# A change to a kernel

A Trainium2 kernel in Tile. Each change is traced through the code before it is run; then its result is given, and at the end why.

## The inputs

From the reference program:

~~~python
D_MODEL = 1024
BATCH = 1
SEQ = 256
DEPTH = 1
D_MIX = D_MODEL
HG_WIDTH = D_MIX // 2
HG_DK = 128
HG_DV = 128
HG_HEADS = HG_WIDTH // HG_DV
HG_CHUNK = 64
NSA_WIDTH = D_MIX - HG_WIDTH
NSA_DH = 64
NSA_HEADS = NSA_WIDTH // NSA_DH
NSA_KV_HEADS = 2
NSA_GROUP = NSA_HEADS // NSA_KV_HEADS
CMP_LEN = 32
CMP_STRIDE = 16
SLC_LEN = 64
SLC_TOPK = 16
WIN = 512
Q_BLOCK = 128
PLE_DIM = 256
PEER_HEADS = 8
PEER_NKEYS = 128
PEER_N = PEER_NKEYS * PEER_NKEYS
PEER_DKEY = 256
PEER_TOPK = 16
PEER_TOKEN_BLOCK = 128
EPS = 1e-6
KV_WIDTH = NSA_KV_HEADS * NSA_DH
SPLIT_SIZES = (HG_WIDTH, HG_WIDTH, HG_WIDTH, HG_WIDTH, NSA_WIDTH,
               KV_WIDTH, KV_WIDTH, KV_WIDTH, KV_WIDTH, KV_WIDTH, KV_WIDTH, 3 * NSA_HEADS)
SPLIT_POINTS = tuple(int(v) for v in np.cumsum(SPLIT_SIZES)[:-1])
D_IN = int(sum(SPLIT_SIZES))
DEPTH_2 = 2
SB_HEADS = 8
SB_HEAD_DIM = 64
SB_WIDTH = SB_HEADS * SB_HEAD_DIM
RET_HEADS = 4
RET_HEAD_DIM = 128
RET_WIDTH = RET_HEADS * RET_HEAD_DIM
def setup_inputs(seed=0):
    out = dict(first_inputs(seed))
    for name, value in second_inputs(seed + 1).items():
        if name != "x":
            out[name + "_2"] = value
    return out
def setup_inputs(seed=0):
    import zlib
    import numpy as np
    out = dict(_drawn_inputs(seed))
    spreads = {}
    factors = {'hg_lb_logits': 4.315,
     'hg_out_norm': 3.004,
     'nsa_q_norm': 2.741,
     'nsa_k_norm': 2.976,
     'ple_gate_norm': 8.0,
     'sb_q_gain_2': 8.0,
     'sb_k_gain_2': 8.0,
     'ret_out_gain_2': 7.243,
     'gla_b_alpha_2': 3.708,
     'gla_out_gain_2': 7.808,
     'ffn_norm_g_2': 3.412,
     'ffn_conv_b_2': 8.0}
    for name, (base, spread) in spreads.items():
        noise = np.random.default_rng([zlib.crc32(name.encode()), seed]).standard_normal(out[name].shape)
        drawn = base * np.exp(spread * noise) if base else spread * noise
        out[name] = __import__('jax').numpy.asarray(drawn.astype(out[name].dtype))
    for name, factor in factors.items():
        out[name] = (out[name] * factor).astype(out[name].dtype)
    return out
~~~

## The kernel

This version passes the check below. Parts that the changes do not touch are left out, as marked.

~~~python
import itertools
import math
from contextlib import ExitStack
import numpy as np
import concourse.bass as bass
import concourse.tile as tile
from concourse import mybir
F32 = mybir.dt.float32
F32R = mybir.dt.float32r
BF16 = mybir.dt.bfloat16
F16 = mybir.dt.float16
U32 = mybir.dt.uint32
# ... lines 13 to 15 left out
P = 128
T = 256
D = 1024
KT = 8
# ... lines 20 to 27 left out
for _n, _w in (("mix_norm", 8), ("out1", 8), ("ffn_norm", 8), ("ple_norm", 8), ("mix_g0", 8), ("mix_g1", 8),
               ("ffn_g0", 8), ("ffn_g1", 8), ("out_even", 8), ("out_odd", 8), ("nsa_q", 1), ("nsa_k", 3),
# ... lines 30 to 33 left out
CST = ["ident", "iota", "seg_ref", "seg_cum", "seg_rest", "after", "before", "ones"]
WSCALE = 2.0 ** 14
AHEAD = 3
class Kern:
    def __init__(self, ctx, nc, tc, A):
        self.nc, self.tc, self.A = nc, tc, A
# ... lines 40 to 43 left out
        self.xs = pool("xs")
# ... lines 45 to 48 left out
    def consts(self):
        nc, A = self.nc, self.A
# ... lines 51 to 54 left out
        for g in range(2):
            for th in range(2):
                cs = slice(g * 512, (g + 1) * 512)
                (nc.scalar if g else nc.sync).dma_start(self.h[:, th, cs], A["x"][:, th, cs])
# ... lines 59 to 65 left out
    def log_exp_tables(self):
        with ExitStack() as es:
            if self.last_act is not None:
# ... lines 69 to 81 left out
    def ps(self):
        return self.smp.tile([P, 512], F32, name="sm", tag="sm")
    def wload(self, src, cols=1024, lo_eng=None):
        self.ahead(AHEAD)
# ... lines 86 to 88 left out
    def ahead(self, n):
        while len(self.early) < n and self.feed:
            self.early.append(self.wload_now(*self.feed.pop(0)))
# ... lines 92 to 100 left out
    def load_early(self):
        A = self.A
        first = {"mix1": lambda: [A["w_in_m"][0, i] for i in range(2)], "peer": lambda: [A["peer_wq"][i] for i in range(2)],
                 "ple": lambda: [A["ple_proj"][i] for i in range(2)], "even": lambda: [A["even_in"][0, i] for i in range(2)],
                 "ffn0": lambda: [A["ffn_up"][0, 0, i] for i in range(2)], "ffn1": lambda: [A["ffn_up"][1, 0, i] for i in range(2)],
                 "odd": lambda: [A["odd_ga"], A["odd_in"][0, 0]]}
        if self.stage is not None:
            self.early = [self.wload_now(w, w.shape[-1], eng) for w, eng in zip(first[self.stage](), (self.nc.gpsimd, None))]
    def mm3(self, ps, a, b, start, stop):
        mm = self.nc.tensor.matmul
        mm(ps, a[0], b[0], start=start, stop=False)
        mm(ps, a[1], b[0], start=False, stop=False)
        mm(ps, a[0], b[1], start=False, stop=stop)
    def mm_chunk(self, accs, xs, w, ks, ncol, first, last, kb0=0):
        xh, xl = xs
        wh, wl = w
        for th in range(2):
            ts = slice(th * P, (th + 1) * P)
            for kk, k in enumerate(ks):
                cs = slice((kb0 + kk) * ncol, (kb0 + kk + 1) * ncol)
                self.mm3(accs[th], (xh[:, k, ts], xl[:, k, ts]), (wh[:, cs], wl[:, cs]),
                         first and kk == 0, last and kk == len(ks) - 1)
    def lin_m(self, xs, chunks, kbs, ncol, ahead_of_last=None):
        accs = [self.accum()[:, :ncol] for _ in range(2)]
        k = 0
        for c, (src, kb) in enumerate(zip(chunks, kbs)):
            w = self.wload(src, kb * ncol)
            if c == len(chunks) - 1 and ahead_of_last is not None:
                ahead_of_last()
            self.mm_chunk(accs, xs, w, range(k, k + kb), ncol, c == 0, c == len(chunks) - 1)
            k += kb
            self.tick()
        return accs
    def defer(self, chunks, fn):
        self.deferred.append([chunks, fn])
    def spread(self, gen, rate=1.0):
        self.spreading.append([gen, rate, 0.0])
    def tick(self):
        for d in self.deferred:
            d[0] -= 1
        ready = [d for d in self.deferred if d[0] <= 0]
        self.deferred = [d for d in self.deferred if d[0] > 0]
        for d in ready:
            d[1]()
        for g in list(self.spreading):
            g[2] += g[1]
            while g[2] >= 1.0:
                g[2] -= 1.0
                if next(g[0], self) is self:
                    self.spreading.remove(g)
                    break
    def flush(self):
        while self.deferred:
            self.tick()
# ... lines 155 to 160 stand in the diff
    def lin_s(self, xs, src, ps):
        self.lin_s_k(xs, self.wload(src), ps, range(KT))
    def lin_s_k(self, xs, w, ps, ks):
        xh, xl = xs
        wh, wl = w
        mm = self.nc.tensor.matmul
        for k in ks:
            cs = slice(k * P, (k + 1) * P)
            mm(ps, wh[:, cs], xh[:, k, :], start=k == 0, stop=False)
            mm(ps, wh[:, cs], xl[:, k, :], start=False, stop=False)
            mm(ps, wl[:, cs], xh[:, k, :], start=False, stop=k == KT - 1)
    def lin_s_pair(self, xs, srcs, pss):
        ws = [self.wload(src) for src in srcs]
        for ks in (range(4), range(4, 8)):
            for w, ps in zip(ws, pss):
                self.lin_s_k(xs, w, ps, ks)
    def new_xs(self):
        return [self.xs.tile([P, KT, T], F32R, name=n, tag=n) for n in ("xh", "xl")]
    def split(self, xs, k, ts, ps, gain):
        nc = self.nc
        xh, xl = xs[0][:, k, ts], xs[1][:, k, ts]
        if gain is None:
            nc.scalar.activation(xh, ps, AF.Copy)
            nc.vector.tensor_tensor(xl, ps, xh.bitcast(F32), op=ALU.subtract)
        else:
            g = self.v(gain, k)
            return [nc.scalar.activation(xh, ps, AF.Identity, scale=g),
                    nc.vector.scalar_tensor_tensor(xl, ps, g, xh.bitcast(F32), op0=ALU.mult, op1=ALU.subtract)]
    def diag(self, r, th):
        dg = self.small.tile([P, P], F32, name="diag", tag="diag", bufs=1)
        self.nc.vector.tensor_scalar(dg, self.c["ident"], r[:, th:th + 1], None, op0=ALU.mult)
        return dg
    def entry(self, g):
        nc = self.nc
        if self.next is None:
# ... lines 196 to 199 left out
        for k in range(4 * g, 4 * g + 4):
            ps = self.ps()
            for th in range(2):
                nc.tensor.transpose(ps[:, th * P:(th + 1) * P], self.h[:, th, k * P:(k + 1) * P], self.c["ident"])
            last = self.split(self.nx, k, slice(0, T), ps[:, :T], self.next)
# ... lines 205 to 213 left out
            nc.vector.tensor_tensor(s2, ss[:, :, 0], ss[:, :, 1], op=ALU.add)
            nc.vector.tensor_scalar(s2, s2, 1.0 / D, EPS, op0=ALU.mult, op1=ALU.add)
            nc.gpsimd.tensor_tensor(r, s2, self.mhalf.to_broadcast([P, 2]), op=ALU.pow)
            nc.vector.tensor_scalar(n, r, -1.0, None, op0=ALU.mult)
            self.rs = [r[:, th:th + 1] for th in range(2)]
            self.nrs = [n[:, th:th + 1] for th in range(2)]
            self.r2 = r
    def leave(self, th, g):
        if self.next is None:
            cs = slice(g * 512, (g + 1) * 512)
            self.nc.sync.dma_start(self.out[:, th, cs], self.h[:, th, cs])
    def rstd_rows(self, pool):
        nc = self.nc
        ones = pool.tile([P, P], F32, name="ones_sq")
        nc.gpsimd.memset(ones, 1.0)
        ps = self.ps()
        for th in range(2):
            nc.tensor.matmul(ps[:, th * P:(th + 1) * P], ones, self.diag(self.r2, th), start=True, stop=True)
        bc = pool.tile([P, T], F32, name="rstd_rows")
        nc.scalar.activation(bc, ps[:, :T], AF.Copy)
        return bc
    def add_h(self, acc, th, g, scale=None):
        hs = self.h[:, th, g * 512:(g + 1) * 512]
        if scale is None:
# ... lines 238 to 257 stand in the diff
                        self.entry(0)
                    self.mm_chunk(accs[g], xs, wc, (2 * cc, 2 * cc + 1), 512, n == 0 and c == 0, n == 1 and c == 1)
                    self.tick()
                if n == 1:
                    for th in range(2):
                        self.add_h(accs[g][th], th, g)
                        self.leave(th, g)
        self.entry(1)
    def head_rstd(self, src, n, d, p=P, tag="sq", scale=None):
        nc = self.nc
        sq = self.wk.tile([P, 512], F32, name="sq", tag=tag, bufs=2 if tag == "sq" else 1)
        nc.scalar.activation(sq[:p, :n * d], src, AF.Square, scale=1.0 if scale is None else scale)
        ss = self.small.tile([P, 16], F32, name="hss", tag="hss" + tag)
        nc.vector.tensor_reduce(ss[:p, :n], sq[:p, :n * d].rearrange("p (n d) -> p n d", n=n), axis=AX.X, op=ALU.add)
        r = self.small.tile([P, 16], F32, name="hrs", tag="hrs" + tag)
        nc.vector.tensor_scalar(ss[:p, :n], ss[:p, :n], 1.0 / d, EPS, op0=ALU.mult, op1=ALU.add)
        nc.gpsimd.tensor_tensor(r[:p, :n], ss[:p, :n], self.mhalf[:p].to_broadcast([p, n]), op=ALU.pow)
        return r[:p, :n]
    def sigmoid(self, out, src, neg):
        nc = self.nc
        nc.scalar.activation(out, src, AF.Exp, scale=neg)
        nc.scalar.activation(out, out, AF.Ln, bias=1.0)
        nc.scalar.activation(out, out, AF.Exp, scale=-1.0)
    def heads_T(self, acc, dst, th, gain):
        nc = self.nc
# ... lines 283 to 286 left out
        def rest():
            ps = self.ps()
            for j in range(4):
                nc.tensor.transpose(ps[:, j * P:(j + 1) * P], qn[:, j * P:(j + 1) * P], self.c["ident"])
            nc.scalar.activation(dst[:, :, th * P:(th + 1) * P], ps.rearrange("p (j t) -> p j t", j=4), AF.Identity, scale=gain)
        self.defer(2 + th, rest)
    def mix1(self):
        nc, tc, A = self.nc, self.tc, self.A
        xs = self.nx
        with ExitStack() as es:
            mp = es.enter_context(tc.tile_pool(name="mix1", bufs=1))
            wk = self.wk = es.enter_context(tc.tile_pool(name="mix1w", bufs=3))
# ... lines 299 to 304 left out
            mixed = mp.tile([P, 2, D], F32, name="mixed")
# ... lines 306 to 308 left out
            accs = self.lin_512(xs, A["w_in_m"], 0)
# ... lines 310 to 313 left out
            accs = self.lin_512(xs, A["w_in_m"], 1)
            for th in range(2):
# ... lines 316 to 322 left out
                def rest(th=th, kn=kn):
                    ps = self.ps()
                    for b in range(2):
                        nc.tensor.transpose(ps[:, b * P:(b + 1) * P], kn[:, b * P:(b + 1) * P], self.c["ident"])
# ... lines 327 to 329 left out
                self.defer(2 + th, rest)
# ... lines 331 to 359 left out
            self.spread(bnd)
# ... lines 361 to 371 left out
            next(comp)
            self.spread(comp)
            logf = mp.tile([P, 2, 512], F32, name="logf")
            key = mp.tile([P, 2, 512], F32, name="key")
            accs = self.lin_512(xs, A["w_in_m"], 2)
            self.finish(comp)
            self.finish(bnd)
            cps.close()
            hp_ = es.enter_context(tc.tile_pool(name="hg", bufs=1))
            nsa = self.nsa(wk, qT, kT, vsb, kcT, vblk, gates, bias, cbias, cmask, mixed)
            self.spread(nsa, 1.5)
# ... lines 383 to 389 left out
            qs = hp_.tile([P, 2, 512], F32, name="qs")
            accs = self.lin_512(xs, A["w_in_m"], 3)
            for th in range(2):
                sg = wk.tile([P, 512], F32, name="sg", tag="w512")
                self.sigmoid(sg, accs[th], self.nrs[th])
                nc.vector.scalar_tensor_tensor(qs[:, th], accs[th], self.rs[th], sg, op0=ALU.mult, op1=ALU.mult)
            E1 = hp_.tile([P, 4, T], F32, name="E1")
            E2 = hp_.tile([P, 4, T], F32, name="E2")
            E3 = hp_.tile([P, 4, T], F32, name="E3")
            kin = hp_.tile([P, 2, 512], F32, name="kin")
            dl = hp_.tile([P, 4, 4], F32, name="dl")
            def decays():
                for th in range(2):
                    ts = slice(th * P, (th + 1) * P)
                    for hp in range(2):
                        ps = self.ps()
                        for i in range(2):
                            h = 2 * hp + i
                            nc.tensor.matmul(ps[:, i * T:(i + 1) * T], logf[:, th, h * P:(h + 1) * P], seg, start=True, stop=True)
                        pv = ps.rearrange("p (h w t) -> p h w t", h=2, w=2)
                        hs = slice(2 * hp, 2 * hp + 2)
                        nc.scalar.activation(E1[:, hs, ts], pv[:, :, 0], AF.Exp)
                        nc.scalar.activation(E2[:, hs, ts], pv[:, :, 0], AF.Exp, scale=-1.0)
                        nc.scalar.activation(E3[:, hs, ts], pv[:, :, 1], AF.Exp)
                    yield
                    self.decayed_key(key, kin, E2, logf, th, ts)
                    nc.vector.tensor_copy(dl[:, :, 2 * th:2 * th + 2], E3[:, :, ts].rearrange("p h (c t) -> p h c t", c=2)[:, :, :, 63])
                    self.decayed_query(qs, th, ts, [E1, E3])
                    yield
            dec = decays()
            self.spread(dec)
            vh = hp_.tile([P, 2, 512], F32, name="vh")
            accs = self.lin_512(xs, A["w_in_m"], 4)
# ... lines 423 to 429 stand in the diff
                self.gate(logf[:, th], accs[th], th)
# ... lines 431 to 437 stand in the diff
        self.sigmoid(sg, acc, self.nrs[th])
        nc.vector.scalar_tensor_tensor(out, acc, self.rs[th], sg, op0=ALU.mult, op1=ALU.mult)
    def decayed_query(self, qs, th, ts, Es):
        nc = self.nc
        ps = self.ps()
        for h in range(4):
            nc.tensor.transpose(ps[:, h * P:(h + 1) * P], qs[:, th, h * P:(h + 1) * P], self.c["ident"])
        for E in Es:
            nc.vector.scalar_tensor_tensor(E[:, :, ts], ps.rearrange("p (h t) -> p h t", h=4), 128 ** -0.5, E[:, :, ts],
                                           op0=ALU.mult, op1=ALU.mult)
    def decayed_key(self, key, kin, E2, logd, th, ts):
        nc = self.nc
        ps = self.ps()
        nc.tensor.matmul(ps, self.c["seg_rest"], logd[:, th], start=True, stop=True)
        er = self.wk.tile([P, 512], F32, name="er", tag="w512")
        nc.scalar.activation(er, ps, AF.Exp)
        nc.gpsimd.tensor_tensor(kin[:, th], key[:, th], er, op=ALU.mult)
        ps = self.ps()
        for h in range(4):
            nc.tensor.transpose(ps[:, h * P:(h + 1) * P], key[:, th, h * P:(h + 1) * P], self.c["ident"])
        nc.vector.tensor_tensor(E2[:, :, ts], ps.rearrange("p (h t) -> p h t", h=4), E2[:, :, ts], op=ALU.mult)
    def compress(self, cp, accs, gates, w1, w2, pe, bmask, kcT, vblk):
        nc, wk = self.nc, self.wk
        X = cp.tile([P, 2, 2, 2, 16, 8], F32, name="cmpx")
        for th in range(2):
# ... lines 463 to 468 left out
            for a in range(4):
                nc.tensor.transpose(ps[:, a * P:(a + 1) * P], ct[:, a * P:(a + 1) * P], self.c["ident"])
            pv = ps.rearrange("p (k g n l u) -> p k g n l u", k=2, g=2, n=8, l=8)
            for kv in range(2):
                for hf in range(2):
                    for u in range(2):
                        pr = slice(u * 64, (u + 1) * 64)
# ... lines 476 to 478 left out
        ps = self.ps()
# ... lines 480 to 490 left out
        nc.scalar.activation(hu, hu, AF.Exp, scale=-2.0 * math.sqrt(2.0 / math.pi))
        nc.vector.tensor_scalar(hu, hu, 1.0, None, op0=ALU.add)
        nc.vector.reciprocal(hu, hu)
        hk = cp.tile([64, 2, 16], F32, name="hk")
        hv = cp.tile([64, 4, 2, 16], F32, name="hv")
        nc.gpsimd.memset(hk, 0.0)
        nc.gpsimd.memset(hv, 0.0)
        h4 = lambda t, kv: t[:, kv * 30:(kv + 1) * 30].rearrange("p (g n) -> p g n", g=2)
        nc.vector.tensor_tensor(hk[:, :, :15], h4(hx, 0), h4(hu, 0), op=ALU.mult)
        nc.vector.tensor_tensor(hv[:, :, :, :15], h4(hx, 1)[:, None].to_broadcast([64, 4, 2, 15]),
                                h4(hu, 1)[:, None].to_broadcast([64, 4, 2, 15]), op=ALU.mult)
        yield
        ps = self.ps()
        nc.tensor.matmul(ps[:32, :64], hk.rearrange("p g n -> p (g n)"), w2[:, 0, :], start=True, stop=True)
        r = self.head_rstd(ps[:32, :64], 1, 64, p=32)
        kc = wk.tile([32, 2, 64], F32, name="kc", tag="kc")
        nc.vector.tensor_scalar(kc, ps[:32, :64][:, None, :].to_broadcast([32, 2, 64]), r, None, op0=ALU.mult)
        ps = self.ps()
        nc.tensor.matmul(ps[:, :64], hv.rearrange("p j g n -> p (j g n)"), w2[:, 1, :], start=True, stop=True)
        nc.vector.tensor_tensor(vblk, ps[:, :64][:, None, :].to_broadcast([P, 8, 64]),
                                bmask[:, :, None].to_broadcast([P, 8, 64]), op=ALU.mult)
        yield
        ps = self.ps()
        nc.tensor.transpose(ps[:, :32], kc.rearrange("p u d -> p (u d)"), self.c["ident"][:32, :32])
        nc.gpsimd.memset(kcT, 0.0)
# ... lines 516 to 522 stand in the diff
        hb = 4 // nb
        S = []
        prev = None
        for c in range(3):
            th, r0 = c // 2, (c % 2) * 64
            s = pool.tile([P, W], F32, name=f"S{c}")
            for b in range(nb):
                ps = self.ps()
                for i in range(hb):
                    h = b * hb + i
                    nc.tensor.matmul(ps[:, i * dv:(i + 1) * dv], kin[r0:r0 + 64, th, h * P:(h + 1) * P],
                                     v[r0:r0 + 64, th, h * dv:(h + 1) * dv], start=True, stop=True)
                if prev is None:
                    nc.scalar.activation(s[:, b * 512:(b + 1) * 512], ps, AF.Copy)
                else:
                    for i in range(hb):
                        h = b * hb + i
                        nc.vector.scalar_tensor_tensor(s[:, h * dv:(h + 1) * dv], prev[:, h * dv:(h + 1) * dv],
                                                       dl[:, h, c:c + 1], ps[:, i * dv:(i + 1) * dv],
                                                       op0=ALU.mult, op1=ALU.add)
            prev = s
            S.append(s)
            yield
        aT = pool.tile([P, 2, 4, P], F32, name="aT")
        nc.gpsimd.memset(aT, 0.0)
        for th in range(2):
            ts = slice(th * P, (th + 1) * P)
            ps = self.ps()
            for h in range(4):
                nc.tensor.matmul(ps[:, h * P:(h + 1) * P], ke[:, h, ts], qe[:, h, ts], start=True, stop=True)
# ... lines 553 to 559 stand in the diff
                    cs = slice(i * dv, (i + 1) * dv)
                    chunks = [c for c in (2 * th, 2 * th + 1) if c > 0]
                    nc.tensor.matmul(ps[:, cs], aT[:, th, h, :], v[:, th, h * dv:(h + 1) * dv], start=True, stop=False,
                                     skip_group_check=True)
                    for c in chunks:
                        r0 = (c % 2) * 64
                        nc.tensor.matmul(ps[r0:r0 + 64, cs], qi[:, h, c * 64:(c + 1) * 64], S[c - 1][:, h * dv:(h + 1) * dv],
                                         start=False, stop=c == chunks[-1], skip_group_check=True)
                r = self.head_rstd(ps, hb, dv)
# ... lines 569 to 574 stand in the diff
        v4 = lambda t: t.rearrange("p (h d) -> p h d", d=64)
        rss, ocss, outs = {}, {}, {}
        def compressed(th):
            ts = slice(th * P, (th + 1) * P)
            sc = wk.tile([P, 8, 16], F32, name="sc", tag="sc")
            ps = self.ps()
            for j in range(4):
                nc.tensor.matmul(ps[:, j * 32:(j + 1) * 32], qT[:, j, ts], kcT.rearrange("p g n -> p (g n)"), start=True, stop=True)
            nc.vector.tensor_tensor(sc, ps[:, :P].rearrange("p (h n) -> p h n", h=8), cbias[:, th], op=ALU.add)
            mx = self.small.tile([P, 8], F32, name="cmx", tag="cmx")
            nc.vector.tensor_reduce(mx, sc, axis=AX.X, op=ALU.max)
            nc.vector.tensor_tensor(sc, sc, mx[:, :, None].to_broadcast([P, 8, 16]), op=ALU.subtract)
            nc.scalar.activation(sc, sc, AF.Exp)
            nc.vector.tensor_tensor(sc, sc, cmask[:, th][:, None, :].to_broadcast([P, 8, 16]), op=ALU.mult)
            rs = rss[th] = self.small.tile([P, 3, 8], F32, name="rs", tag="rs")
            nc.vector.tensor_reduce(rs[:, 0], sc, axis=AX.X, op=ALU.add)
            nc.vector.tensor_scalar(rs[:, 0], rs[:, 0], 1e-30, None, op0=ALU.max)
            yield
            ps = self.ps()
            nc.tensor.transpose(ps[:, :P], sc.rearrange("p h n -> p (h n)"), self.c["ident"])
            scT = wk.tile([P, P], F32, name="scT", tag="scT")
            nc.scalar.activation(scT, ps[:, :P], AF.Copy)
            yield
            oc = self.ps()
            nc.tensor.matmul(oc, scT, vblk.rearrange("p h d -> p (h d)"), start=True, stop=True)
# ... lines 600 to 602 left out
        def head(th, s):
            ts = slice(th * P, (th + 1) * P)
            nk = (th + 1) * P
            b0 = 0 if th == 0 else P
            nb = th + 1
            q4, i = s // 4, s % 4
            j, g = s // 2, s % 2
            pr = slice(g * 64, (g + 1) * 64)
# ... lines 611 to 625 left out
            for b in range(2):
                for kb in range(nb):
                    nc.tensor.transpose(pt[:, (b * nb + kb) * P:(b * nb + kb + 1) * P], p[:, b, kb * P:(kb + 1) * P],
                                        self.c["ident"])
            pf = pT[:, :, :nb, :]
            pi = pt[:, :2 * nb * P].rearrange("p (b k t) -> p b k t", b=2, k=nb)
# ... lines 632 to 639 left out
            for b in range(2):
                for kb in range(nb):
                    nc.tensor.matmul(o[:, (b * 4 + i) * 64:(b * 4 + i + 1) * 64], pT[:, b, kb, :], vsb[:, kb, b, g, :],
                                     start=kb == 0, stop=kb == nb - 1)
            if i == 3:
                ocs = ocss[th]
                hs = slice(4 * q4, 4 * q4 + 4)
# ... lines 647 to 657 left out
            if s == 7:
                r = self.head_rstd(ocs, 8, 64, tag="n512")
                nc.vector.tensor_tensor(v4(mixed[:, th, 512:]), v4(ocs), r[:, :, None].to_broadcast([P, 8, 64]), op=ALU.mult)
# ... lines 661 to 663 left out
    def pipelined(self, starts):
        live = []
        starts = list(starts)
        while starts or live:
            if starts:
                live.append(starts.pop(0))
            live = [g for g in live if next(g, self) is not self]
            yield
    def peer(self):
        nc, tc, A = self.nc, self.tc, self.A
        xs = self.nx
        HB = 64
# ... lines 676 to 679 left out
        with ExitStack() as es:
# ... lines 681 to 683 left out
            xn = [pp.tile([P, KT, T], F32R, name=n) for n in ("xnh", "xnl")]
            sT = pp.tile([P, 2, T], F32, name="sT")
            wp = pp.tile([P, 2, T], F16, name="wp")
            G = [(g1p.tile([P, HB, T], F32, name="G1"), 0)]
# ... lines 688 to 694 left out
            with ExitStack() as es2:
                sp = es2.enter_context(tc.tile_pool(name="sel", bufs=1))
                gen = self.select(sp, xs, xn, sT, wp)
                next(gen)
                self.run(gen, HB, up)
            g2p = es.enter_context(tc.tile_pool(name="g2", bufs=1))
            G += [(self.xs.tile([P, KT, T], F32, name=n, tag=n), HB + 8 * i) for i, n in enumerate(("xh", "xl"))]
            G.append((g2p.tile([P, HB - 16, T], F32, name="G2"), HB + 16))
# ... lines 703 to 706 left out
            def down(b):
                g = hidden(b)
                wh, wl = ring[0][:, b % KT, :], ring[1][:, b % KT, :]
                nc.scalar.activation(wh, g, AF.Copy)
                nc.vector.tensor_tensor(wl, g, wh.bitcast(F32), op=ALU.subtract)
                held.append(((wh, wl), self.wload(A["peer_v"][b]), b == 0))
# ... lines 713 to 717 left out
    def mm_rows(self, acc, held, last, scale=None):
        if last:
            self.load_early()
        for g in range(2):
            for th in range(2):
                ts, ds = slice(th * P, (th + 1) * P), slice(g * 512, (g + 1) * 512)
                if last and g == 1 and th == 1:
                    self.entry(0)
                for i, ((ah, al), (wh, wl), first) in enumerate(held):
                    self.mm3(acc[th][g], (ah[:, ts], al[:, ts]), (wh[:, ds], wl[:, ds]), first, last and i == len(held) - 1)
# ... lines 728 to 733 left out
    def run(self, gen, n, step):
        total = next(gen)
        done = 0
        for i in range(n):
            step(i)
            while done < total * (i + 1) / n:
                w = next(gen, None)
                if w is None:
                    break
                done += w
        for _ in gen:
            pass
    def select(self, sp, xs, xn, sT, wp):
        nc, A = self.nc, self.A
# ... lines 748 to 752 left out
        def top16(row, val, idx):
            for r in range(2):
                e = slice(r * 8, (r + 1) * 8)
# ... lines 756 to 765 left out
        for q4 in range(4):
            qT = sp.tile([P, 4, T], F32, name="pqT", tag="pqT", bufs=1)
            for i in range(2):
# ... lines 769 to 776 left out
                for j in range(2):
                    self.lin_s(xs, w[j], acc[:, j * T:(j + 1) * T])
                    next(todo, None)
# ... lines 780 to 801 left out
        for th in range(2):
# ... lines 803 to 821 left out
            for c in range(2):
                for q in range(4):
                    hs = slice(2 * q, 2 * q + 2)
# ... lines 825 to 838 left out
        for th in range(2):
# ... lines 840 to 847 left out
            for i in range(3):
                nc.tensor.transpose(ps[:, i * P:(i + 1) * P], out3[:, i, :], self.c["ident"])
            ts = slice(th * P, (th + 1) * P)
            nc.scalar.activation(sT[:, :, ts], ps[:, :2 * P].rearrange("p (i t) -> p i t", i=2), AF.Copy)
            rest = sp.tile([P, P], F32, name="rest")
            nc.scalar.activation(wp[:, 0, ts], ps[:, 2 * P:3 * P], AF.Copy, scale=WSCALE)
            nc.vector.scalar_tensor_tensor(rest, ps[:, 2 * P:3 * P], WSCALE, wp[:, 0, ts], op0=ALU.mult, op1=ALU.subtract)
            nc.scalar.activation(wp[:, 1, ts], rest, AF.Copy)
            yield 1
    def combine(self, ohp, sT, wp, G, half):
# ... lines 858 to 860 left out
        for t8 in range(T // 8):
            ps = self.ps()
            for q in range(2):
                t0 = t8 * 8 + q * NT
                a = ohp.tile([P, NT, 64], F16, name="oha", tag="oha")
                nc.vector.tensor_tensor(a, self.c["iota"][:, None, half * 64:(half + 1) * 64].to_broadcast([P, NT, 64]),
# ... lines 867 to 883 left out
        nc, A = self.nc, self.A
# ... lines 885 to 896 left out
    def ple(self):
        nc, tc, A = self.nc, self.tc, self.A
        with tc.tile_pool(name="ple", bufs=1) as pool, tc.tile_pool(name="plew", bufs=2) as wk:
            pp = self.ple_proj(pool)
            xs = self.nx
            def ahead():
                self.load_early()
                self.entry(0)
            for g in range(2):
                accs = self.lin_512(xs, A["ple_gate"], g, ahead if g else None)
                for th in range(2):
                    sg = wk.tile([P, 512], F32, name="psg", tag="psg")
                    self.last_act = nc.scalar.activation(sg, accs[th], AF.Sigmoid, scale=self.rs[th])
                    cs = slice(g * 512, (g + 1) * 512)
                    nc.vector.tensor_tensor(sg, sg, pp[:, th, cs], op=ALU.mult)
                    nc.vector.tensor_tensor(self.h[:, th, cs], self.h[:, th, cs], sg, op=ALU.add)
                    self.leave(th, g)
            self.entry(1)
    def even(self):
        nc, tc, A = self.nc, self.tc, self.A
        self.log_exp_tables()
        xs = self.nx
        W = A["even_in"]
        with ExitStack() as es:
            mp = es.enter_context(tc.tile_pool(name="even", bufs=1))
            wk = self.wk = es.enter_context(tc.tile_pool(name="evenw", bufs=3))
# ... lines 923 to 927 left out
            mixed = mp.tile([P, 2, D], F32, name="mixed2")
# ... lines 929 to 932 left out
            for i, (dst, gn) in enumerate(((qT, qg), (kT, self.v("sb_k")))):
                accs = self.lin_512(xs, W, i)
# ... lines 935 to 937 left out
            accs = self.lin_512(xs, W, 2)
# ... lines 939 to 941 left out
            stick = self.stick(wk, qT, kT, vs, mixed)
            self.spread(stick, 1.0)
            rT = [mp.tile([P, 4, T], F32, name=n) for n in ("rqT", "rkT")]
            for i in range(2):
                accs = self.lin_512(xs, W, 3 + i)
                for th in range(2):
                    a3 = accs[th].rearrange("p (h u d) -> p h u d", h=4, u=2)
                    t1 = wk.tile([P, 512], F32, name="rt1", tag="w512")
                    t2 = wk.tile([P, 4, 2, 64], F32, name="rt2", tag="w512b", bufs=2)
                    nc.vector.scalar_tensor_tensor(t1.rearrange("p (h d) -> p h d", h=4),
                                                   accs[th].rearrange("p (h d) -> p h d", h=4), self.rs[th],
                                                   rope[:, th, 0][:, None, :].to_broadcast([P, 4, P]), op0=ALU.mult, op1=ALU.mult)
                    sn = rope[:, th, 1].rearrange("p (u d) -> p u d", u=2)
                    for u in range(2):
                        nc.vector.scalar_tensor_tensor(t2[:, :, u, :], a3[:, :, 1 - u, :], self.rs[th],
                                                       sn[:, u][:, None, :].to_broadcast([P, 4, 64]), op0=ALU.mult, op1=ALU.mult)
                    nc.gpsimd.tensor_tensor(t1, t1, t2.rearrange("p h u d -> p (h u d)"), op=ALU.add)
                    def rest(i=i, th=th, t1=t1):
                        ps = self.ps()
                        for h in range(4):
                            nc.tensor.transpose(ps[:, h * P:(h + 1) * P], t1[:, h * P:(h + 1) * P], self.c["ident"])
                        nc.scalar.activation(rT[i][:, :, th * P:(th + 1) * P], ps.rearrange("p (h t) -> p h t", h=4), AF.Copy)
                    self.defer(1 + th, rest)
            vr = mp.tile([P, 2, 512], F32, name="rvs")
            accs = self.lin_512(xs, W, 5)
            for th in range(2):
                nc.scalar.activation(vr[:, th], accs[th], AF.Identity, scale=self.rs[th])
            self.flush()
# ... lines 970 to 980 stand in the diff
        def head(h):
            sT = wk.tile([P, 384], F32, name="rsT", tag="rsT")
            ps = self.ps()
            nc.tensor.matmul(ps[:, :T], rT[1][:, h, :P], rT[0][:, h, :], start=True, stop=True)
            nc.tensor.matmul(ps[:, T:384], rT[1][:, h, P:], rT[0][:, h, P:], start=True, stop=True)
            nc.vector.tensor_tensor(sT, ps[:, :384], decay[:, h], op=ALU.mult)
            yield
            if h == 0:
                o.extend(self.ps() for _ in range(2))
            hs = slice(h * P, (h + 1) * P)
            nc.tensor.matmul(o[0][:, hs], sT[:, :P], vr[:, 0, hs], start=True, stop=True)
            nc.tensor.matmul(o[1][:, hs], sT[:, P:T], vr[:, 0, hs], start=True, stop=False)
            nc.tensor.matmul(o[1][:, hs], sT[:, T:384], vr[:, 1, hs], start=False, stop=True)
        yield from self.pipelined(head(h) for h in range(4))
        v4 = lambda t: t.rearrange("p (h d) -> p h d", h=4)
        for th in range(2):
            r = self.head_rstd(o[th], 4, P)
            nc.vector.tensor_tensor(v4(mixed[:, th, 512:]), v4(o[th]), r[:, :, None].to_broadcast([P, 4, P]), op=ALU.mult)
            yield
        for th in range(2):
            nc.vector.tensor_tensor(mixed[:, th, 512:], mixed[:, th, 512:], sg[:, th], op=ALU.mult)
    def stick(self, wk, qT, kT, vs, mixed):
        nc = self.nc
        dg = lambda t: t.rearrange("p (c t) -> p c t", c=3)[:, 0:3:2, :]
        mk = self.c["before"][:, None, :].to_broadcast([P, 2, P])
        outs = {}
        def head(h):
            q4, i = h // 4, h % 4
            j, pr = h // 2, slice((h % 2) * 64, (h % 2) * 64 + 64)
# ... lines 1010 to 1024 left out
            nc.tensor.matmul(sfx[:, :P], self.c["after"], l1[:, :P], start=True, stop=True)
            nc.tensor.matmul(sfx[:, P:T], self.c["after"], l1[:, P:T], start=True, stop=False)
            nc.tensor.matmul(sfx[:, P:T], self.c["ones"], l1[:, T:384], start=False, stop=True)
            nc.tensor.matmul(sfx[:, T:384], self.c["after"], l1[:, T:384], start=True, stop=True)
# ... lines 1029 to 1037 left out
            hs = slice(h * 64, (h + 1) * 64)
# ... lines 1039 to 1041 left out
            if i == 3:
                nc.scalar.activation(mixed[:, :, q4 * T:(q4 + 1) * T], o.rearrange("p (u c) -> p u c", u=2), AF.Copy)
        yield from self.pipelined(head(h) for h in range(8))
    def odd(self):
        nc, tc, A = self.nc, self.tc, self.A
        self.log_exp_tables()
        xs = self.nx
        xh, xl = xs
        with ExitStack() as es:
            mp = es.enter_context(tc.tile_pool(name="odd", bufs=1))
            wk = self.wk = es.enter_context(tc.tile_pool(name="oddw", bufs=3))
# ... lines 1053 to 1055 left out
            mixed = mp.tile([P, 2, D], F32, name="mixed3")
            wh, wl = self.wload(A["odd_ga"], 128)
            ga = self.ps()
            for k in range(KT):
                cs = slice(k * 16, (k + 1) * 16)
                mm = nc.tensor.matmul
                mm(ga[:16, :T], wh[:, cs], xh[:, k, :], start=k == 0, stop=False)
                mm(ga[:16, :T], wh[:, cs], xl[:, k, :], start=False, stop=False)
                mm(ga[:16, :T], wl[:, cs], xh[:, k, :], start=False, stop=k == KT - 1)
# ... lines 1065 to 1078 left out
            accs = self.lin_512(xs, A["odd_in"], 0)
# ... lines 1080 to 1082 left out
            accs = self.lin_512(xs, A["odd_in"], 1)
            for th in range(2):
                nc.scalar.activation(qs[:, th], accs[th], AF.Identity, scale=self.rs[th])
            E1 = mp.tile([P, 4, T], F32, name="gE1")
            E2 = mp.tile([P, 4, T], F32, name="gE2")
            kin = mp.tile([P, 2, 512], F32, name="gkin")
            dl = mp.tile([P, 4, 4], F32, name="gdl")
            def decays():
                for th in range(2):
                    ts = slice(th * P, (th + 1) * P)
                    ps = self.ps()
                    for h in range(4):
                        nc.tensor.matmul(ps[:, h * P:(h + 1) * P], la[:, th, h * P:(h + 1) * P], self.c["seg_cum"], start=True, stop=True)
                    pv = ps.rearrange("p (h t) -> p h t", h=4)
                    nc.scalar.activation(E1[:, :, ts], pv, AF.Exp)
                    nc.scalar.activation(E2[:, :, ts], pv, AF.Exp, scale=-1.0)
                    yield
                    self.decayed_key(key, kin, E2, la, th, ts)
                    nc.vector.tensor_copy(dl[:, :, 2 * th:2 * th + 2], E1[:, :, ts].rearrange("p h (c t) -> p h c t", c=2)[:, :, :, 63])
                    yield
                    self.decayed_query(qs, th, ts, [E1])
                    yield
            dec = decays()
            self.spread(dec)
            v = mp.tile([P, 2, D], F32, name="gv")
            for g in range(2):
                accs = self.lin_512(xs, A["odd_in"], 2 + g)
# ... lines 1110 to 1128 stand in the diff
        LAG = 2
        with tc.tile_pool(name=f"ffn{l}", bufs=LAG + 2) as wk, tc.tile_pool(name=f"ffnc{l}", bufs=1) as fc:
            act = {}
            held = []
            for f in range(NF + LAG):
                if f < NF:
                    if f == 0:
                        u, v = [self.accum()[:, :T] for _ in range(2)]
                        self.lin_s_pair(xs, [A["ffn_up"][l, f, i] for i in range(2)], (u, v))
                        rows = self.rstd_rows(fc)
                    else:
                        ps = self.ps()
                        u, v = ps[:, :T], ps[:, T:]
                        self.lin_s(xs, A["ffn_up"][l, f, 0], u)
                        self.lin_s(xs, A["ffn_up"][l, f, 1], v)
                    w = lambda j: self.v(f"cw{l}", 3 * f + j)
                    un = wk.tile([P, T], F32, name="un", tag="un")
                    nc.vector.tensor_tensor(un, u, rows, op=ALU.mult)
                    u = un
                    y = wk.tile([P, T], F32, name="y", tag="y")
                    nc.scalar.activation(y, u, AF.Identity, scale=w(2), bias=self.v(f"cb{l}", f))
                    nc.vector.scalar_tensor_tensor(y[:, 1:], u[:, :T - 1], w(1), y[:, 1:], op0=ALU.mult, op1=ALU.add)
                    nc.vector.scalar_tensor_tensor(y[:, 2:], u[:, :T - 2], w(0), y[:, 2:], op0=ALU.mult, op1=ALU.add)
                    self.last_act = nc.scalar.activation(y, y, AF.Silu)
# ... lines 1153 to 1160 left out
                if b >= 0:
# ... lines 1162 to 1164 left out
                    held.append(((ah, al), self.wload(A["ffn_down"][l, b]), b == 0))
# ... lines 1166 to 1170 left out
def body(nc, tc, A, out, stages=STAGES):
    with ExitStack() as ctx:
        k = Kern(ctx, nc, tc, A)
        k.out = out
        k.stage, k.next = stages[0], GAIN[stages[0]]
# ... lines 1176 to 1178 left out
        for i, s in enumerate(stages):
            k.stage = stages[i + 1] if i + 1 < len(stages) else None
            k.next = GAIN.get(k.stage)
# ... lines 1182 to 1193 left out
def _constants():
# ... lines 1195 to 1200 left out
    mats = {"ident": s == t, "ones": np.ones((P, P)), "seg_ref": cum.astype(f) - ref.astype(f), "seg_cum": cum,
# ... lines 1202 to 1204 left out
    def nb(tt, nk):
        d = (np.arange(tt, tt + P)[:, None] - np.arange(nk)[None, :]).astype(f)
        return np.where(d[:, None] >= 0, -slopes[None, :, None] * d[:, None], f(NEG))
    nsa = np.concatenate([nb(0, P), nb(P, T)], 2)
# ... lines 1209 to 1224 left out
    th = lambda a: a.reshape(2, P, *a.shape[1:]).swapaxes(0, 1)
    return {"cmat": cmat, "nsa_bias": nsa, "cmp_bias": th(cb), "cmp_mask": th(cm), "cmp_bm": bm, "decay": decay, "rope": th(rope)}
def prepare(I):
    r = {}
    th = lambda a: a.reshape(2, P, *a.shape[1:]).swapaxes(0, 1)
# ... lines 1230 to 1233 left out
    hq, hf, hi, hg, nq, kc, vc, ks, vs, kw, vw, ng = np.split(w, cut, axis=1)
# ... lines 1235 to 1237 left out
    r["w_in_c"] = np.concatenate([kc, vc, ng], 1).reshape(KT, P, 280).transpose(1, 0, 2).reshape(P, KT * 280)
# ... lines 1239 to 1244 left out
    r["w_out_m"] = _m(np.concatenate([wo[:512], nsa_rows(wo[512:])], 0))
    r["peer_wq"] = _s(I["peer_wq"][0])
    r["peer_keys"] = I["peer_keys"][0].reshape(16, P, P).transpose(2, 0, 1)
    r["peer_u"] = I["peer_u"][0].reshape(P, P, KT, P).transpose(0, 3, 2, 1).reshape(P, P, D)
# ... lines 1249 to 1252 left out
    r["even_out"] = _m(I["even_w_out_2"][0])
    wi = I["odd_w_in_2"][0]
    gq, gk, gv, gr, ga = np.split(wi, [512, 1024, 2048, 3072], axis=1)
    r["odd_in"] = _m(np.concatenate([gk, gq, gv, gr], 1))
    r["odd_ga"] = ga.reshape(KT, P, 16).transpose(1, 0, 2).reshape(P, 128)
    r["walpha"] = np.concatenate([I["gla_w_alpha_2"][0], I["gla_b_alpha_2"]], 0)
    r["odd_out"] = _m(I["odd_w_out_2"][0])
# ... lines 1260 to 1264 left out
    vecs = {"mix_norm": I["mix_norm"][0], "out1": np.concatenate([I["hg_out_norm"][0], nsa_rows(I["nsa_out_norm"][0])[:, 0]]),
# ... lines 1266 to 1268 left out
            "out_even": np.concatenate([one] + [I["ret_out_gain_2"][0]] * 4),
            "out_odd": np.concatenate([I["gla_out_gain_2"][0]] * 4),
# ... lines 1271 to 1279 left out
def kernel(**inputs):
# ... lines 1281 to 1284 left out
    A = {n: nc.dram_tensor(f"in_{n}", a.shape, F32, kind="ExternalInput").ap() for n, a in arrays.items()}
# ... lines 1286 to 1290 left out
~~~

## The check

Each version is built for the chip and then run in the instruction-level simulator with its race detector on. The run must end, and the outputs must be finite and agree with the reference within bounds. A version can fail by a data race, a semaphore race, a deadlock, NaN or inf, wrong values, a read of memory that it has not written, or a refusal by the build. The simulator fills memory that was never written with NaN and refuses most reads of bytes that still belong to an earlier tile. Tile gives a tile its slot at its first write; tiles of one tag take their slots in the order in which the code first writes them, while other ready work may be reordered; a deadlock over slots is found when the kernel is built. The race detector takes semaphore waits and drains, with what follows from them, as order. Queue order serves between TensorE's matmuls and transposes, except in the row-tile case below; on another engine it does not order a compute instruction's write after an earlier compute instruction's read, whatever the distance. It also counts as data races, when nothing orders them, two engines on one PSUM bank and 32-partition quadrant, reads included; two matmuls from different row tiles of one tiling mode into one bank and quadrant; and two Pool instructions in which different Q7 cores both read or both write the same 16 partitions, the cores being counted from each operand's start partition. A wait on an engine's compute instruction covers its earlier compute instructions. Most reads of SBUF or PSUM bytes last written under another tensor's name are refused, padding included.

## Change 1, to the kernel above

~~~diff
--- before.py
+++ after.py
@@ -155,6 +155,8 @@
     def finish(self, gen):
         for _ in gen:
             pass
+        self.unspread(gen)
+    def unspread(self, gen):
         self.spreading = [g for g in self.spreading if g[0] is not gen]
     def lin_512(self, xs, w, g, ahead_of_last=None):
         return self.lin_m(xs, [w[g, c] for c in range(4)], [2] * 4, 512, ahead_of_last)
@@ -238,20 +240,23 @@
             self.nc.vector.tensor_tensor(hs, acc, hs, op=ALU.add)
         else:
             self.nc.vector.scalar_tensor_tensor(hs, acc, scale, hs, op0=ALU.mult, op1=ALU.add)
-    def proj_out(self, pool, mixed, w, gain, first, rest=None):
-        xs = [pool.tile([P, KT, T], F32R, name=n) for n in ("mxh", "mxl")]
+    def proj_operand(self, pool):
+        return [pool.tile([P, KT, T], F32R, name=n) for n in ("mxh", "mxl")]
+    def proj_half(self, xs, mixed, half, gain):
+        for k in range(4 * half, 4 * half + 4):
+            ps = self.ps()
+            for th in range(2):
+                self.nc.tensor.transpose(ps[:, th * P:(th + 1) * P], mixed[:, th, k * P:(k + 1) * P], self.c["ident"])
+            self.split(xs, k, slice(0, T), ps[:, :T], gain)
+    def proj_out(self, xs, mixed, w, gain, rest):
         accs = [[self.accum() for _ in range(2)] for _ in range(2)]
-        for n, half in enumerate((first, 1 - first)):
-            if n == 1 and rest is not None:
+        for n in range(2):
+            if n == 1:
                 self.finish(rest)
-            for k in range(4 * half, 4 * half + 4):
-                ps = self.ps()
-                for th in range(2):
-                    self.nc.tensor.transpose(ps[:, th * P:(th + 1) * P], mixed[:, th, k * P:(k + 1) * P], self.c["ident"])
-                self.split(xs, k, slice(0, T), ps[:, :T], gain)
+                self.proj_half(xs, mixed, 1, gain)
             for g in range(2):
                 for c in range(2):
-                    cc = 2 * half + c
+                    cc = 2 * n + c
                     wc = self.wload(w[g, cc])
                     if n == 1 and g == 1 and c == 1:
                         self.load_early()
@@ -423,7 +428,7 @@
             for th in range(2):
                 nc.scalar.activation(vh[:, th], accs[th], AF.Identity, scale=self.rs[th])
             self.finish(dec)
-            rec = self.recurrence(hp_, E1, E2, E3, kin, vh, dl, 128, [mixed[:, th, :512] for th in range(2)])
+            rec = self.recurrence(hp_, E1, E2, E3, kin, vh, dl, 128, [mixed[:, th, :512] for th in range(2)], [])
             self.spread(rec, 3.0)
             accs = self.lin_512(xs, A["w_in_m"], 5)
             for th in range(2):
@@ -431,7 +436,9 @@
             self.finish(rec)
             for th in range(2):
                 nc.vector.tensor_tensor(mixed[:, th, :512], mixed[:, th, :512], logf[:, th], op=ALU.mult)
-            self.proj_out(mp, mixed, A["w_out_m"], "out1", 0, nsa)
+            px = self.proj_operand(mp)
+            self.proj_half(px, mixed, 0, "out1")
+            self.proj_out(px, mixed, A["w_out_m"], "out1", nsa)
     def gate(self, out, acc, th):
         nc = self.nc
         sg = self.wk.tile([P, 512], F32, name="gsg", tag="w512")
@@ -516,7 +523,7 @@
         for g in range(2):
             pr = slice(g * 64, (g + 1) * 64)
             nc.scalar.activation(kcT[pr, g], ps[pr, g * 16:(g + 1) * 16], AF.Identity, scale=self.v("nsa_k", 0)[pr])
-    def recurrence(self, pool, qe, ke, qi, kin, v, dl, dv, out):
+    def recurrence(self, pool, qe, ke, qi, kin, v, dl, dv, out, done):
         nc = self.nc
         W = 4 * dv
         nb = W // 512
@@ -553,7 +560,8 @@
             nc.vector.copy_predicated(aT[:, th], self.c["seg_cum"].bitcast(U32)[:, None, :].to_broadcast([P, 4, P]),
                                       ps.rearrange("p (h t) -> p h t", h=4))
             yield
-            for b in range(nb):
+        for b in range(nb):
+            for th in range(2):
                 ps = self.ps()
                 for i in range(hb):
                     h = b * hb + i
@@ -569,6 +577,8 @@
                 nc.vector.tensor_tensor(out[th][:, b * 512:(b + 1) * 512].rearrange("p (h d) -> p h d", h=hb),
                                         ps.rearrange("p (h d) -> p h d", h=hb),
                                         r[:, :, None].to_broadcast([P, hb, dv]), op=ALU.mult)
+                if th == 1:
+                    done.append(b)
                 yield
     def nsa(self, wk, qT, kT, vsb, kcT, vblk, gates, bias, cbias, cmask, mixed):
         nc = self.nc
@@ -970,11 +980,14 @@
             sg = mp.tile([P, 2, 512], F32, name="rsg")
             ret = self.retention(wk, rT, vr, decay, sg, mixed)
             self.spread(ret, 1.0)
-            accs = self.lin_512(xs, W, 6)
+            px = self.proj_operand(mp)
+            def ahead():
+                self.finish(stick)
+                self.proj_half(px, mixed, 0, "out_even")
+            accs = self.lin_512(xs, W, 6, ahead)
             for th in range(2):
                 self.gate(sg[:, th], accs[th], th)
-            self.finish(stick)
-            self.proj_out(mp, mixed, A["even_out"], "out_even", 0, ret)
+            self.proj_out(px, mixed, A["even_out"], "out_even", ret)
     def retention(self, wk, rT, vr, decay, sg, mixed):
         nc = self.nc
         o = []
@@ -1110,19 +1123,32 @@
                 for th in range(2):
                     nc.scalar.activation(v[:, th, g * 512:(g + 1) * 512], accs[th], AF.Identity, scale=self.rs[th])
             self.finish(dec)
-            rec = self.recurrence(mp, E1, E2, E1, kin, v, dl, 256, [mixed[:, th] for th in range(2)])
-            self.spread(rec, 1.0)
+            done = []
+            rec = self.recurrence(mp, E1, E2, E1, kin, v, dl, 256, [mixed[:, th] for th in range(2)], done)
+            self.spread(rec, 1.2)
             sg = mp.tile([P, 2, D], F32, name="osg")
+            px = self.proj_operand(mp)
+            def gated():
+                for g in range(2):
+                    while g not in done:
+                        next(rec)
+                        yield
+                    cs = slice(g * 512, (g + 1) * 512)
+                    for th in range(2):
+                        nc.vector.tensor_tensor(mixed[:, th, cs], mixed[:, th, cs], sg[:, th, cs], op=ALU.mult)
+                    yield g
+            rest = gated()
+            def ahead():
+                self.unspread(rec)
+                while next(rest) != 0:
+                    pass
+                self.proj_half(px, mixed, 0, "out_odd")
             for g in range(2):
-                accs = self.lin_512(xs, A["odd_in"], 4 + g)
+                accs = self.lin_512(xs, A["odd_in"], 4 + g, ahead if g else None)
                 for th in range(2):
                     self.gate(sg[:, th, g * 512:(g + 1) * 512], accs[th], th)
-            self.finish(rec)
-            for g in range(2):
-                cs = slice(g * 512, (g + 1) * 512)
-                for th in range(2):
-                    nc.vector.tensor_tensor(mixed[:, th, cs], mixed[:, th, cs], sg[:, th, cs], op=ALU.mult)
-            self.proj_out(mp, mixed, A["odd_out"], "out_odd", 0)
+            self.spread(rest)
+            self.proj_out(px, mixed, A["odd_out"], "out_odd", rest)
     def ffn(self, l):
         nc, tc, A = self.nc, self.tc, self.A
         xs = self.nx
~~~

### Trace

1. Hunks in order.
 - `finish` now calls a new `unspread`; this is Python bookkeeping on `self.spreading`.
 - `proj_out` is divided into `proj_operand` (tiles mxh, mxl), `proj_half` (`ps` tiles, `split`) and the matmul loop over `n`, with `cc = 2 * n + c`.
 - mix1: `recurrence` gets `[]`. `proj_half(px, mixed, 0, "out1")` comes before `proj_out`.
 - `recurrence`: a new argument `done`, and the output loop moves out of the `th` loop and becomes b-major.
 - even: `finish(stick)` and the first half's transposes move into `ahead`, before the last chunk of projection 6.
 - odd: rate 1.2, the generator `gated`, `ahead` in the last chunk of projection 5, and `rest` spread over `proj_out`.

2. `proj_out` indices. All three old callers passed `first=0`, so `half` took 0 and then 1, which is exactly `n`. `cc` is 0,1 and then 2,3 as before. Start is `n == 0 and c == 0` and stop is `n == 1 and c == 1`, both unchanged. `proj_half` for half 1 covers k=4..7, columns 512:1024, and the gain index k is still passed. mxh and mxl have the same shape, names and pool as before, so the space is the same. Their new first writers are the `split` calls for k=0..3, which precede `mm_chunk` with n=0. That mm_chunk reads k = 2*cc and 2*cc+1, so 0..3. Each read slice is written under its own name.

3. mix1 order. Do the transposes read a finished `mixed[:, :, :512]`? `self.finish(rec)` and the two multiplications by `logf` precede `proj_half`. The nsa generator writes `mixed[:, th, 512:]` and is finished at n=1, before half 1. Accumulator tiles take their banks at their first matmul, which followed these transposes in the old version too. The order of the projection's own smp tiles is unchanged here.

4. `recurrence` with dv=128: nb=1, hb=4. Yields: three for S, two for aT, then b0/th0 and b0/th1, seven in all. With rate 3.0 and four ticks there are up to 12 calls, and `finish` covers any rest. aT holds both `th` in separate slices and one memset covers it, so computing both before any output overwrites nothing. Does the output block use a stale `ts`? Its printed lines use `th`, `h`, `cs`, `c` and `r0`; `cs` is set in the loop. `chunks` is (1) for th=0 and (2,3) for th=1, as before. Each `ps` is written, read and dropped inside one step, so no bank is held over a yield.

5. odd, by hand. dv=256 gives nb=2, hb=2, with nine yields: S0, S1, S2, aT0, aT1, b0t0, b0t1 (`done=[0]`), b1t0, b1t1 (`done=[0,1]`). The four ticks of g=0 and three of g=1 precede `ahead`: 7 × 1.2 = 8.4, so 8 calls. Rounding near 2.0 on tick five only moves one call to tick six. At `ahead`, `done` is [0] and rec rests after b1t0. It is not exhausted, so `next(rec)` cannot raise inside the generator.

6. `ahead` in odd: `unspread(rec)` removes the entry outside any `tick`. `next(rest)` finds 0 in `done`, multiplies columns 0:512 for both th and yields 0, so the while loop ends. Who wrote `sg[:, th, 0:512]`? The `gate` calls after g=0's `lin_512`, earlier in code. Who wrote `mixed[:, th, 0:512]`? Outputs b0t0 and b0t1. A cell of b=1 touches only `out[th][:, 512:1024]`. The first half is complete when `proj_half` transposes it.

7. Second half in odd. `spread(rest)` at rate 1: tick 1 of `proj_out` resumes with g=1, runs b1t1 and yields None. Tick 2 sees 1 in `done`, multiplies 512:1024 and yields 1. `sg[:, th, 512:1024]` was written by the g=1 gates, issued before `spread(rest)`. Tick 3 exhausts it, and `tick` removes it and breaks. `finish(rest)` on an exhausted generator is empty. Could `next(rest) != 0` mistake None or 1? None continues the loop, and 1 is not reached in `ahead`.

8. TensorE order in `ahead`. The lin accumulators are open with three chunks in; the transposes go into separate smp tiles. The Trainium skill's PSUM page says `first_mm` clears bits only in the output's own bank and quadrants, and two live tiles never share a bank. The last chunk then adds on intact bits. The transposes wait for VectorE multiplications that need only earlier rec matmuls and g=0 gates, none of which needs the last chunk. No cycle. The weights `w` are already loaded and held, and `ahead` loads none.

9. even. Before `ahead`, three ticks advance `ret`: head 0 stage 1, then head 0 stage 2 (two `o` banks), then head 1. `finish(stick)` follows with those two banks held. The old code reached `finish(stick)` after four ticks with the same two held. The smp buffer count is in omitted lines, but stick's live tiles plus two `o` is no higher than before. `proj_half` needs one tile at a time, as it did with `o` held in the old `proj_out`.

10. Does `ret` touch `sg` before the gates? Its yields: five from `pipelined`, one per th in the rstd loop, and the `sg` multiplications on call 8. Four ticks in projection 6 give four calls; call 8 falls in `proj_out`, after both gates. Columns 0:512 come from stick at i == 3 for q4=0,1, complete after `finish(stick)`; retention writes only 512: onwards.

11. Engines and operands. No new instruction form appears: transposes, ScalarE and VectorE splits, and VectorE multiplies over SBUF. px differs from the input `xs` that the last chunk still reads, and `entry(0)` still comes after that input's last matmul. Cross-engine order on `mixed` and px comes from Tile's dependency tracking in code order.

12. Weighing. No certain fault was found. The riskiest new access is the odd stage's early transpose of `mixed[:, :, 0:512]` inside the open projection; it is closed by `while next(rest) != 0` with `done.append(b)` only at th == 1. The remaining risk is slot pressure in unseen pool sizes, where the demand does not grow. The forecast is a pass.

Verdict before the run: it passes the check (chance of passing: 89 in 100).

### Result

The version passed the check.

## Why change 1 passed

A near version read memory that it had not written, or went out of bounds:

~~~text
RuntimeError: Attempt to read data for sbuf tensor osg_15428 (id: 2191) accessed memory that's potentially conflicting with
  - mxh_12493 (line 244, 
~~~

From that version to this one:

~~~diff
--- before.py
+++ after.py
@@ -1126,5 +1126,5 @@
             done = []
             rec = self.recurrence(mp, E1, E2, E1, kin, v, dl, 256, [mixed[:, th] for th in range(2)], done)
-            self.spread(rec, 1.6)
+            self.spread(rec, 1.2)
             sg = mp.tile([P, 2, D], F32, name="osg")
             px = self.proj_operand(mp)
@@ -1143,5 +1143,4 @@
                 while next(rest) != 0:
                     pass
-                self.spread(rest)
                 self.proj_half(px, mixed, 0, "out_odd")
             for g in range(2):
@@ -1149,4 +1148,5 @@
                 for th in range(2):
                     self.gate(sg[:, th, g * 512:(g + 1) * 512], accs[th], th)
+            self.spread(rest)
             self.proj_out(px, mixed, A["odd_out"], "out_odd", rest)
     def ffn(self, l):
~~~

The fragile place is the second-half multiply in `gated`, which reads `sg[:, th, cs]` for columns 512:1024. The gates after the g=1 `lin_512` are the only writers of those bytes. Here `self.spread(rest)` stands after that loop, so the multiply is traced after the gates.

The near version had `self.spread(rest)` inside `ahead`. `lin_m` calls `ahead_of_last()`, then `mm_chunk`, then `self.tick()`, and only later returns for the gates. At rate 1.6, seven ticks give 11.2, enough for all nine yields of `rec`, so `done` was already `[0, 1]`. The closing tick then resumed `rest` at g=1, skipped the while loop and multiplied by unwritten `osg`. The message names `osg` against `mxh_12493`, likely an earlier stage's operand.

At 1.2 only eight calls precede `ahead` and `done` is `[0]`. By the code either edit alone would avert that read: at 1.2 an early spread would only run the last `rec` step. Neither mix was run. The rule, from the check and the message, is that most reads need bytes last written under that tensor's name. Tile orders accesses as traced and cannot add a missing earlier write.

On a chip. No chip run of this version is shown, and a pass in the simulator leaves that open.

The trace in hindsight. The forecast was right. Step 7 decided it: the second-half gates are "issued before `spread(rest)`", the very line the near version had moved. Steps 5 and 6 recount correctly: nine yields, 8.4 giving eight calls, and `done` at `[0]` when `ahead` starts. No step's conclusion is false, but step 9 lists the stages of `ret` loosely: by `pipelined`, tick two runs head 0's second stage and head 1's first, and tick three runs head 1's second and head 2's first. The two `o` banks it counts are unaffected. Step 12 names the early transpose as the riskiest access, while the near run failed on the `sg` read that step 7 had closed. Step 9 rested on left-out lines, the `smp` buffer count and stick's tiles; the pass settles that slot doubt for the build and the simulator.

To carry over. When a generator is spread over a projection whose results it consumes, count the ticks left inside that projection after registration, including the one after the last chunk. Check that no resumed step can read a tile whose writes come only after the projection returns.
